# A change to a kernel

A Trainium2 kernel in Tile. Each change is traced through the code before it is run; then its result is given, and at the end why.

## The inputs

From the reference program:

~~~python
D_MODEL = 1024
BATCH = 1
SEQ = 1024
DEPTH = 2
GRID_W = 64
CTX_LEN = 256
HEAD = 64
D_RWKV = D_MODEL // 2
H_RWKV = D_RWKV // HEAD
D_CONV = D_MODEL // 4
D_FOUR = D_MODEL - D_RWKV - D_CONV
FOUR_GROUP = 64
G_FOUR = D_FOUR // FOUR_GROUP
LORA_W = 64
LORA_A = 64
LORA_G = 128
D_RWKV_IN = 3 * D_RWKV + 2 * LORA_W + 2 * LORA_A + LORA_G
RWKV_SPLITS = (D_RWKV, 2 * D_RWKV, 3 * D_RWKV, 3 * D_RWKV + LORA_W, 3 * D_RWKV + 2 * LORA_W,
               3 * D_RWKV + 2 * LORA_W + LORA_A, 3 * D_RWKV + 2 * LORA_W + 2 * LORA_A)
D_IN = D_RWKV_IN + 3 * D_CONV + D_FOUR
CONV_W = 3
N_GROUPS = 4
EXPERTS_PER_GROUP = 8
N_EXPERTS = N_GROUPS * EXPERTS_PER_GROUP
TOP_K = 2
D_EXPERT = D_MODEL // 2
MOE_BLOCK = 128
RMS_EPS = 1e-6
GN_EPS = 64e-5
kernel_name = "hybrid_rwkv7_shortconv_fourier_hmoe_dit"
_drawn_inputs = setup_inputs
def setup_inputs(seed: int = 0) -> dict:
    key = jax.random.key(seed)
    k = jax.random.split(key, 32)
    f32 = jnp.float32
    L, D = DEPTH, D_MODEL
    def nrm(i, shape, s):
        return jax.random.normal(k[i], shape, f32) * s
    return {
        "x": nrm(0, (BATCH, SEQ, D), 1.0),
        "c": nrm(1, (BATCH, D), 1.0),
        "ctx": nrm(2, (BATCH, CTX_LEN, D), 1.0),
        "c_ctx": nrm(3, (D,), 1.0),
        "ada_w": nrm(4, (L, D, 6 * D), 0.5 * D ** -0.5),
        "ada_b": nrm(5, (L, 6 * D), 0.02),
        "norm1_g": 1.0 + nrm(6, (L, D), 0.05),
        "norm2_g": 1.0 + nrm(7, (L, D), 0.05),
        "w_in": nrm(8, (L, D, D_IN), D ** -0.5),
        "mu_shift": jax.random.uniform(k[9], (L, D_RWKV_IN), f32),
        "decay_w0": jax.random.uniform(k[10], (L, 2, D_RWKV), f32, -6.0, -1.0),
        "decay_w2": nrm(11, (L, 2, LORA_W, D_RWKV), 0.5 * LORA_W ** -0.5),
        "iclr_a0": nrm(12, (L, 2, D_RWKV), 0.1),
        "iclr_a2": nrm(13, (L, 2, LORA_A, D_RWKV), 0.5 * LORA_A ** -0.5),
        "gate_g2": nrm(14, (L, LORA_G, D_RWKV), LORA_G ** -0.5),
        "k_k": 0.85 + nrm(15, (L, D_RWKV), 0.05),
        "k_a": 1.0 + nrm(16, (L, D_RWKV), 0.05),
        "r_k": nrm(17, (L, H_RWKV, HEAD), 0.1),
        "gn_w": 1.0 + nrm(18, (L, D_RWKV), 0.05),
        "gn_b": nrm(19, (L, D_RWKV), 0.02),
        "conv_w": nrm(20, (L, CONV_W, D_CONV), 0.5),
        "conv_gain": 1.0 + nrm(21, (L, D_CONV), 0.05),
        "four_gain": 1.0 + nrm(22, (L, D_FOUR), 0.05),
        "w_out": nrm(23, (L, D, D), D ** -0.5),
        "router_g_w": nrm(24, (L, D, N_GROUPS), D ** -0.5),
        "router_g_b": nrm(25, (L, N_GROUPS), 0.01),
        "router_e_w": nrm(26, (L, D, N_EXPERTS), D ** -0.5),
        "router_e_b": nrm(27, (L, N_EXPERTS), 0.01),
        "exp_gate": nrm(28, (L, N_EXPERTS, D, D_EXPERT), D ** -0.5),
        "exp_up": nrm(29, (L, N_EXPERTS, D, D_EXPERT), D ** -0.5),
        "exp_down": nrm(30, (L, N_EXPERTS, D_EXPERT, D), D_EXPERT ** -0.5),
        "final_g": 1.0 + nrm(31, (D,), 0.05),
    }
def setup_inputs(seed=0):
    import zlib
    import numpy as np
    out = dict(_drawn_inputs(seed))
    spreads = {}
    factors = {'decay_w2': 4.782,
     'iclr_a0': 5.141,
     'k_a': 2.698,
     'gn_w': 4.719,
     'gn_b': 7.865,
     'conv_gain': 3.537,
     'four_gain': 3.595,
     'router_g_b': 20.278,
     'router_e_b': 21.201,
     'norm2_g': 2.686}
    for name, (base, spread) in spreads.items():
        noise = np.random.default_rng([zlib.crc32(name.encode()), seed]).standard_normal(out[name].shape)
        drawn = base * np.exp(spread * noise) if base else spread * noise
        out[name] = __import__('jax').numpy.asarray(drawn.astype(out[name].dtype))
    for name, factor in factors.items():
        out[name] = (out[name] * factor).astype(out[name].dtype)
    return out
~~~

## The kernel

This version passes the check below. Parts that the changes do not touch are left out, as marked.

~~~python
import math
import numpy as np
from contextlib import contextmanager, nullcontext
import concourse.bass as bass
import concourse.tile as tile
import concourse.bacc as bacc
from concourse import mybir
F32 = mybir.dt.float32
F32R = mybir.dt.float32r
I32 = mybir.dt.int32
U32 = mybir.dt.uint32
AF = mybir.ActivationFunctionType
OP = mybir.AluOpType
AX = mybir.AxisListType
PSUM = bass.MemoryType.PSUM
DRAM = bass.MemoryType.DRAM
P = 128
D = 1024
L = 1024
LC = 256
T = L + LC
NT = T // P
KD = D // P
# ... lines 24 to 28 left out
C = 64
NCH = T // C
CC = math.exp(-0.5)
EPS = 1e-6
GN_EPS = 64e-5
# ... lines 34 to 40 stand in the diff
W_SCAN = (3, 3, 4)
NL, NH, NW, N2, NS = 14, 16, 9, 2, 14
HT, HC = T // 2, NCH // 2
# ... lines 44 to 49 left out
NV = _o
class Pace:
# ... lines 52 to 57 stand in the diff
            self.left = 0.0
            self.one(nullcontext())
    def start(self, stream):
        self.stream = stream
        self.cost = next(stream)
    def point(self, mm, weight):
        self.points.append((mm.ins, weight))
# ... lines 65 to 71 stand in the diff
            self.cost = self.stream.send(ctx)
        except StopIteration:
# ... lines 74 to 80 stand in the diff
        total = sum(w for _, w in points)
        for ins, w in points:
            self.left += w * n / total
            first = True
            while self.cost is not None and self.left > self.cost / 2:
                self.left -= self.cost
                self.one(self.tc.issue_after(ins) if first else nullcontext())
                first = False
    def free(self, n=1e9, until=None):
        while self.cost is not None and n > 0 and not (until and until()):
            n -= self.cost
            self.one(nullcontext())
class K:
    def __init__(self, tc, a):
        self.tc, self.nc, self.a = tc, tc.nc, a
    def vec(self, n, i=0, w=None):
        o, ww = VOFF[n]
        return self.vt[:, o + i:o + i + (w or 1)]
# ... lines 99 to 104 left out
    def wk(self, shape, dt):
        return self.sb.tile(shape, dt, name="wk", bufs=NW)
    def st(self, shape, dt):
        self.nst = (self.nst + 1) % NS
        return self.sc.tile(shape, dt, name=f"st{self.nst}", bufs=1)
# ... lines 110 to 116 stand in the diff
        first = traced[-1]
        yield
        assert self.nc.cur_bb is cur
# ... lines 120 to 126 stand in the diff
                                                                            mybir.DependencyReason.DATA), reason="in_order")
            before[i.engine] = i.name
# ... lines 129 to 132 left out
    def consts(self, pool):
        nc, a = self.nc, self.a
        self.ident = pool.tile([P, P], F32, name="ident")
# ... lines 136 to 147 left out
        self.wc = [pool.tile([P, 4, NCH], F32, name=f"wc{d}") for d in range(2)]
# ... lines 149 to 164 left out
    def ada(self, cols, wt, bt, ps, dst=None):
        nc, a = self.nc, self.a
        st = {}
# ... lines 168 to 179 left out
        def work(k, ws):
            if k == 0:
                st["ps"] = ps()
            for q, p in enumerate(part):
                nc.tensor.matmul(st["ps"][p, :], self.cc[:, k, :], ws[q // 2][:, q % 2 * 512:q % 2 * 512 + 512],
                                 start=(k == 0), stop=(k == KD - 1))
            if k < KD - 1:
                return
            b = st["b"]
            for q, (p, (l, cs)) in enumerate(zip(part, half)):
                nc.vector.tensor_tensor(b[p, :], st["ps"][p, :], b[p, :], op=OP.add)
                if dst is None:
                    nc.sync.dma_start(self.mod[l][:, cs], b[p, :])
                    continue
                pt = ps()
                for j in range(4):
                    nc.tensor.matmul(pt[:, 2 * j:2 * j + 2], b[p, j * P:(j + 1) * P], self.ident[p, p], start=True,
                                     stop=True)
                nc.vector.tensor_copy(dst[:, 4 * q:4 * q + 4].rearrange("p q s -> p (q s)"), pt[:, :8])
# ... lines 199 to 205 left out
        nc.scalar.activation(sd, ss, AF.Sqrt, bias=self.eps[:, 0:1], scale=1.0 / n)
# ... lines 207 to 209 left out
    def begin(self, l):
        tc, nc = self.tc, self.nc
        self.hp = tc.alloc_tile_pool(name="hp", bufs=1, reuse_waits="tile")
        self.hh = self.hp.tile([P, KD, T], F32R, name="hh")
        self.hl_ = self.hp.tile([P, KD, T], F32R, name="hl")
        self.n1 = tc.alloc_tile_pool(name="n1", bufs=2, reuse_waits="tile")
        self.n1p = tc.alloc_tile_pool(name="n1p", bufs=2, space=PSUM, reuse_waits="tile")
        self.am = self.n1.tile([P, 8, 2], F32, name="am", bufs=1)
        self.vt = self.vts[l]
        self.pre = {}
    def begun(self):
# ... lines 221 to 229 stand in the diff
        return wh, wl
    def scales(self):
# ... lines 232 to 235 left out
    def norm1(self, t0, xs):
        nc = self.nc
        n, w = len(xs), 1 if t0 < 2 else 0
        for k in range(KD):
# ... lines 240 to 242 left out
            hf = self.n1.tile([P, 512], F32, name="hf", bufs=3)
            if k % 2:
                nc.scalar.activation(hf[:, :n * P], ps[:, :n * P], AF.Identity, bias=self.mc[:, k, w:w + 1],
                                     scale=self.am[:, k, w:w + 1])
# ... lines 247 to 251 left out
    def start(self, x):
        nc, tc = self.nc, self.tc
        self.begin(0)
        wp = tc.alloc_tile_pool(name="ad", bufs=2, side="right", reuse_waits="tile")
        pp = tc.alloc_tile_pool(name="adp", bufs=1, space=PSUM, reuse_waits="tile")
        w_a = lambda: wp.tile([P, 1024], F32, name="w", bufs=10)
        p_a = lambda: pp.tile([P, 512], F32, name="ps", bufs=2)
        b_a = lambda: wp.tile([P, 512], F32, name="b", bufs=2)
        mc = self.ada([(0, 0), (0, D)], w_a, b_a, p_a, self.mc)
        xs = []
# ... lines 262 to 273 left out
        for t0, n in ((0, 2), (2, 4), (6, 4)):
# ... lines 275 to 278 left out
    def inproj(self, l, last):
# ... lines 280 to 283 left out
        sp = tc.alloc_tile_pool(name="ip", bufs=1, reuse_waits="tile")
        un = tc.alloc_tile_pool(name="un", bufs=1, side="right", reuse_waits="tile")
        pp = tc.alloc_tile_pool(name="ipp", bufs=1, space=PSUM, reuse_waits="tile")
        qp = tc.alloc_tile_pool(name="ipq", bufs=1, space=PSUM, reuse_waits="tile")
        up = tc.alloc_tile_pool(name="unp", bufs=1, space=PSUM, side="right", reuse_waits="tile")
        pace = Pace(tc)
        om = sp.tile([P, 15], F32, name="om")
        nc.vector.tensor_scalar(om, self.vec("mu", 0, 15), -1.0, 1.0, op0=OP.mult, op1=OP.add)
        hka = sp.tile([P, 4], F32, name="hka")
        nc.vector.tensor_scalar(hka, self.vec("ka", 0, 4), 0.5, None, op0=OP.mult)
        oka = sp.tile([P, 4], F32, name="oka")
# ... lines 295 to 307 left out
        zs = sp.tile([P, T], F32, name="zs")
        nc.gpsimd.memset(zs, 0.0)
        bk_ = [up, 2]
# ... lines 311 to 317 stand in the diff
                    for i, (w, h) in enumerate(((wh, hh), (wh, hl), (wl, hh))):
                        with (yield n / 512):
                            if ps is None:
                                ps = pp.tile([P, 512], F32, name="pb", bufs=2)
                                pace.open = True
                            mm = nc.tensor.matmul(ps[:, :n], w[:, k, :], h[:, k, c0:c0 + n], start=(k == 0 and i == 0),
                                                  stop=(k == KD - 1 and i == 2))
# ... lines 325 to 331 stand in the diff
            return un.tile([P, D], F32, name=tags[-1], bufs=2 if tags[-1] == "X" else 1)
        adas, loaded = [], []
        for c0 in (2 * D, 4 * D):
            adas += self.ada([(l, c0), (l, c0 + D)], w_a, lambda: un.tile([P, 512], F32, name="kd", bufs=2),
                             lambda: qp.tile([P, 512], F32, name="pq"))
        def between():
            while adas and len(loaded) < 3:
                loads, work = adas.pop(0)
                loaded.append((work, loads()))
            if loaded:
                work, ws = loaded.pop(0)
                work(ws)
        def evac(new):
            dst = []
            def use(ps, sl):
                if not dst:
                    dst.append(new())
                nc.scalar.activation(dst[0][:, sl], ps, AF.Copy)
# ... lines 350 to 356 stand in the diff
            zl = z[:, LC:].rearrange("p (r c) -> p r c", c=64)
            sl = zs[:, LC:].rearrange("p (r c) -> p r c", c=64)
            nc.sync.dma_start(sl[0:P:4, :, 1:], zl[0:P:4, :, :-1])
            nc.sync.dma_start(sl[1:P:4, :, :-1], zl[1:P:4, :, 1:])
            nc.sync.dma_start(zs[2:P:4, LC + 64:], z[2:P:4, LC:T - 64])
            nc.sync.dma_start(zs[3:P:4, LC:T - 64], z[3:P:4, LC + 64:])
            if ctx:
# ... lines 364 to 374 stand in the diff
            def late():
                ps = qp.tile([P, 512], F32, name="pl")
                for t in range(NT):
                    with pace.after() if t == 0 else nullcontext():
                        nc.tensor.matmul(ps[:, 2 * t:2 * t + 2], sq[:, t * P:(t + 1) * P], self.hsel2, start=True,
                                         stop=True)
                inv = sp.tile([P, NT, 2], F32, name="inv", bufs=2)
                invf = inv.rearrange("q t e -> q (t e)")
                nc.scalar.activation(invf, ps[:, :2 * NT], AF.Sqrt)
                nc.vector.tensor_scalar(invf, invf, 1e-12, None, op0=OP.max)
                nc.vector.reciprocal(invf, invf)
                invs.append(inv)
            pace.defer(Q_LATE, late)
        def heads(p, hf, k, inv):
            kk = un.tile([P, HT], F32, name="kk")
            ps = bank()
            for t in range(5):
                for e in range(2):
                    nc.tensor.matmul(ps[64 * e:64 * e + 64, t * P:(t + 1) * P],
                                     inv[:, 5 * hf + t, e:e + 1].to_broadcast([P, 64]), self.ident, start=True, stop=True)
            nc.vector.scalar_tensor_tensor(kk, k[:, hf * HT:(hf + 1) * HT], self.vec("kk", p), ps[:, :HT],
                                           op0=OP.mult, op1=OP.mult)
            return kk.rearrange("q (c t) -> q c t", t=C)
        cv = lambda t, hf: t[:, hf * HT:(hf + 1) * HT].rearrange("q (c t) -> q c t", t=C)
        flat = lambda v: v.rearrange("q c t -> q (c t)")
        def gates(p, hf, d, lw, la):
            t0 = hf * HT
            hs = slice(64 * d, 64 * d + 64)
            sg = un.tile([P, HC, C], F32, name="sg")
            aa = un.tile([P, HC, C], F32, name="aa")
            for i, (w, src, dst) in enumerate(((w2, lw, sg), (a2, la, aa))):
                ps = bank().rearrange("q (h t) -> q h t", h=2)[:, :, :320]
                for q in range(2):
                    mm = nc.tensor.matmul(ps[:, q], w[hs, p * P:(p + 1) * P],
                                          src[hs, t0 + 320 * q:t0 + 320 * (q + 1)], start=True, stop=True)
                pace.point(mm, W_GATE[i])
                nc.scalar.activation(flat(dst).rearrange("q (h t) -> q h t", h=2), ps, AF.Tanh,
# ... lines 412 to 440 stand in the diff
            else:
# ... lines 442 to 447 stand in the diff
                nc.sync.dma_start(self.prD[p][:, hf * HT:(hf + 1) * HT], flat(kds[0]))
            return ar, bk
        def attn(p, hf, d, ar, bk):
# ... lines 451 to 453 left out
            img = slice(hf * HC, (hf + 1) * HC)
            Xs = [un.tile([P, 2, HC, C], F32, name="X", bufs=2) for _ in range(2)]
            for c0, n in ((0, 4), (4, 3), (7, 3)):
# ... lines 457 to 462 left out
                pace.point(mm, W_ATTN)
                for e in range(2):
# ... lines 465 to 484 stand in the diff
                    for e in range(2):
                        h = half(e)
                        mm = nc.tensor.matmul(ps[:, e, c], left(e, c0 + c), self.ident[h, h], start=True, stop=True)
                pace.point(mm, W_ATTN)
                bt = un.tile([P, 5, P], F32, name="bt", bufs=2)
                nc.scalar.activation(bt[:, :n].rearrange("q c (e d) -> q c e d", e=2),
# ... lines 491 to 496 stand in the diff
                gt, tmp = (un.tile([P, w], F32, name=name)[:n] for w, name in ((1024, "gt"), (256, "tmp")))
            else:
                gt = new()[:n]
                gt, tmp = gt[:, :1024], gt[:, 1024:1280]
            img = self.blocks(j0, n)
            nc.sync.dma_start(gt, img)
            gt = gt.rearrange("q (i a) -> q i a", a=32)
            nc.gpsimd.memset(gt.rearrange("q s t -> q (s t)")[:, 0:1024:33], 1.0)
            for j in range(30, 0, -1):
                w = 31 - j
                tv = tmp[:, :j * w].rearrange("q (i a) -> q i a", a=w)
                eng.tensor_tensor(tv, gt[:, 0:j, j:j + 1].to_broadcast([n, j, w]),
                                  gt[:, j:j + 1, j + 1:32].to_broadcast([n, j, w]), op=OP.mult)
                eng.tensor_tensor(gt[:, 0:j, j + 1:32], gt[:, 0:j, j + 1:32], tv, op=OP.add)
            def finish():
                nc.sync.dma_start(img, gt.rearrange("q i a -> q (i a)"))
            return finish
        def merge(u, new, bank="pq"):
            p, hf, d = places[u]
# ... lines 516 to 520 left out
            for e, (r, o) in enumerate(ro):
                m = 2 * u + e
                nc.vector.memset(AM[o, :, lo], 0.0)
# ... lines 524 to 530 stand in the diff
                        with ctx:
                            nc.tensor.matmul(pq[r, c, :], AM[r, c, lo], self.ident[r, r], start=True, stop=True)
# ... lines 533 to 538 stand in the diff
                        for r, o in ro:
                            with ctx:
                                if st == 0:
# ... lines 542 to 544 left out
                            ctx = nullcontext()
                    pace.point(mm, W_MERGE)
                    for e, (r, o) in enumerate(ro):
                        if st == 0:
# ... lines 549 to 561 stand in the diff
                    for t in range(n):
                        with pace.after() if t == 0 else nullcontext():
                            nc.tensor.transpose(ps[:, t].rearrange("q e d -> q (e d)"),
                                                zo[:, (t0 + t) * P:(t0 + t + 1) * P], self.ident)
                    vt = un.tile([P, 4, 2, C], F32, name="bt", bufs=2)
                    nc.scalar.activation(vt[:, :n], ps[:, :n], AF.Copy)
# ... lines 568 to 574 stand in the diff
            z = dst[0]
            yield from project(19 + i, times(z), not last)
# ... lines 577 to 619 left out
        def fourier(i):
            f = sp.tile([P, T], F32, name="lw")
# ... lines 622 to 647 left out
                nc.tensor.matmul(ps[0:1, s * P:(s + 1) * P], pe[:, 640 + s:641 + s], cs_[0][:, 0:P], start=True, stop=True)
            xe = cs_[0][0:1, 256 * (i + 1):256 * (i + 2)].rearrange("q (s c) -> q s c", s=2)
# ... lines 650 to 669 stand in the diff
                yield from spill(i)
            yield from gate()
            ys = []
            for i in range(2):
                ys.append((yield from conv(i)))
            if bk_[1] > 1:
                yield pace.HOLD
            yield from conv_norm(ys)
            cs_.append(sp.tile([P, T], F32, name="zs"))
            nc.sync.dma_start(cs_[0][:, :256], a["dft_ch"])
            for i in range(2):
                yield from fourier(i)
        lw = []
        self.pace = pace
        units = [(p, hf, d) for p in range(2) for hf in range(2) for d in range(2)]
        units += [(p, 0, d) for p in (2, 3) for d in range(2)]
# ... lines 686 to 726 stand in the diff
        def beside():
            last_inv = inverse(14, 2, nc.gpsimd, lambda: sp.tile([P, T], F32, name="v"))
            for fin, u, n in ((inverting, 12, Q_AT[0]), (last_inv, 14, Q_AT[1])):
# ... lines 730 to 733 left out
                ms = [merge(u, lambda: sp.tile([P, T], F32, name="zs")), merge(u + 1, by_l, "pl")]
# ... lines 735 to 741 stand in the diff
            while pace.cost is not None:
                pace.feed(Q_SCAN)
# ... lines 744 to 747 left out
    def fourier2(self, last, sp, pp):
        nc, a = self.nc, self.a
        ns, nt = (1, 4) if last else (2, 5)
        xcs, st = [], {}
        def first():
# ... lines 753 to 757 left out
            st["xe"] = xe = sp.tile([1, 2, 256], F32, name="xe", bufs=1)
# ... lines 759 to 763 left out
        def finish(ps_u, v, m, n=2):
# ... lines 765 to 783 left out
            ps = pp.tile([P, 2, 256], F32, name="pl")
# ... lines 785 to 807 left out
            ps = pp.tile([P, 2, 256], F32, name="pl")
# ... lines 809 to 863 left out
        sp, pp = self.sc, self.scp
# ... lines 865 to 868 left out
        seq = [list(range(10)), [1, 0] + list(range(9, 1, -1))]
# ... lines 870 to 963 left out
    def whole(g):
        while True:
            try:
                next(g)
            except StopIteration as e:
                return e.value
    def reader(self, l):
        nc, a = self.nc, self.a
        sp, pp = self.sp, self.scp
# ... lines 973 to 1044 left out
        sp, pp = self.sp, self.pp
# ... lines 1046 to 1126 left out
        p_a = lambda: pp.tile([P, 512], F32, name="pl")
# ... lines 1128 to 1143 left out
    NOV = 18
    def router(self, last, R):
        nc, a = self.nc, self.a
        sp, pp = self.sp, self.pp
        V = nc.vector
        NOV = self.NOV
# ... lines 1150 to 1225 left out
                V.tensor_copy(R["gate"][:, t, 0:1], den[:, i])
                V.tensor_tensor(R["gate"][:, t, 1:2], den[:, i], ed[:, i], op=OP.mult)
# ... lines 1228 to 1243 left out
        def primary():
            rows(R["gat"][:, 0:NE], R["sca"][:, 0:NE], ids, 32)
        def finish():
# ... lines 1247 to 1249 left out
            ct = pp.tile([P, 32], F32, name="pl")
# ... lines 1251 to 1279 left out
            for c in range(2):
# ... lines 1281 to 1294 left out
                for i0 in range(0, m, 2):
# ... lines 1296 to 1304 left out
                    pid = pp.tile([P, NOV], F32, name="pl")
                    for i, (ro, bo) in enumerate(rb_):
                        nc.tensor.matmul(pid, ro, bo[:, :NOV], start=i == 0, stop=i == 1)
                    V.tensor_tensor(val, val, pid, op=OP.add)
# ... lines 1309 to 1315 stand in the diff
        for xg in xgs:
            nc.gpsimd.memset(xg, 0.0)
# ... lines 1318 to 1339 left out
        def turn(x, k4):
            if k4 == 0:
                x.xT = [self.wk([P, KD, P], F32R) for _ in range(2)]
            pt = pp.tile([P, 4, P], F32, name=("pl", "pm")[k4])
            for k in range(4):
                kk = k4 * 4 + k
                nc.tensor.transpose(pt[:, k, :], x.xg[:, kk * P:(kk + 1) * P], self.ident)
            self.split(x.xT[0][:, k4 * 4:k4 * 4 + 4], x.xT[1][:, k4 * 4:k4 * 4 + 4], pt)
        PASS = ((0, 0), (0, 1), (1, 0))
        def up(x, h):
# ... lines 1350 to 1353 left out
            for k in range(2):
                kk = 2 * h + k
# ... lines 1356 to 1360 left out
            x.s = self.sb.tile([P, 512], F32, name="s2", bufs=N2)
            nc.scalar.activation(x.s, x.g, AF.Sigmoid)
            nc.vector.tensor_tensor(x.s, x.s, x.g, op=OP.mult)
            nc.vector.tensor_tensor(x.s, x.s, x.u, op=OP.mult)
# ... lines 1365 to 1373 stand in the diff
            for f in range(4):
                dw = x.cut.pop(8 + f)
# ... lines 1376 to 1391 left out
        xs = {}
        def ask():
            e, i = next(asked, (None, None))
            if e is not None:
# ... lines 1396 to 1401 stand in the diff
                ask()
            x = xs[0]
            for h in range(3):
                cut(x, 2 * h, 2 * h + 1)
# ... lines 1406 to 1415 stand in the diff
                if e:
                    out(xs.pop(e - 1))
# ... lines 1418 to 1455 left out
        xts = [self.residual(xmid, t) for t in range(t0, t0 + 4)]
# ... lines 1457 to 1478 left out
    def residual(self, xmid, t):
        xt = self.wk([P, D], F32)
        self.nc.sync.dma_start(xt, xmid[t * P:(t + 1) * P, :])
        return xt
# ... lines 1483 to 1488 stand in the diff
        def row(src):
            r = self.xg()
# ... lines 1491 to 1493 left out
        xs, t0 = [], 2 if last else 0
        for t in range(2 if last else 0, NT):
# ... lines 1496 to 1502 left out
            xt = xts.pop(0) if xts else self.residual(xmid, t)
            y0 = sp.tile([P, D], F32, name="y0", bufs=5)
# ... lines 1505 to 1513 stand in the diff
            r = sp.tile([P, 1], F32, name="r")
            nc.scalar.activation(r, ss, AF.Sqrt, bias=self.eps[:, 0:1], scale=1.0 / D)
# ... lines 1516 to 1521 left out
            nc.vector.tensor_scalar(y0, xt, r, None, op0=OP.mult)
            xs.append(y0)
# ... lines 1524 to 1529 stand in the diff
    return (np.cos(ang) * scale), (np.sin(ang) * scale)
def host(inputs):
    f = lambda v: np.ascontiguousarray(np.asarray(v), dtype=np.float32)
    I = {k: np.asarray(v) for k, v in inputs.items()}
# ... lines 1534 to 1566 left out
    I = {k: np.asarray(v) for k, v in inputs.items()}
# ... lines 1568 to 1581 left out
    I = {k: np.asarray(v) for k, v in inputs.items()}
# ... lines 1583 to 1595 left out
def trace(tc, a, out):
# ... lines 1597 to 1602 left out
    k.rlD = [[dram(f"rlD{d}{e}", [NCH, P, 4, 2 * C]) for e in range(2)] for d in range(2)]
    k.abD = [dram(f"abD{d}", [NCH // 2, P, 2, 4, 2 * C]) for d in range(2)]
    k.btD = [dram(f"btD{d}", [NCH, P, 4, P]) for d in range(2)]
    k.prD, k.vT = dram("prD", [4, P, T]), dram("vT", [4, P, T])
    k.vE = [dram(f"vE{e}", [T, 256]) for e in range(2)]
    k.fD = dram("fD", [2, P, T])
    k.lgT = dram("lgT", [P, T])
# ... lines 1610 to 1615 left out
    xs = [a["x0"], dram("x1", [T, D])]
    xmid, hx = dram("xmid", [T, D]), dram("hx", [T, D])
    yb = dram("yb", [2 * T, D])
    cp = tc.alloc_tile_pool(name="const", bufs=1)
# ... lines 1620 to 1622 left out
        vts.append(cp.tile([P, NV], F32, name=f"vt{l}"))
# ... lines 1624 to 1626 left out
    R = {"gate": cp.tile([P, NT, 2], F32, name="gate"), "gat": cp.tile([P, nb], I32, name="gat"),
         "sca": cp.tile([P, nb], I32, name="sca"), "nov": cp.tile([1, 1], I32, name="nov"),
         "ovx": cp.tile([1, k.NOV], I32, name="ovx")}
    k.start(xs[0])
    for l in range(DEPTH):
        last = l == DEPTH - 1
        beside = k.inproj(l, last)
        k.sc = tc.alloc_tile_pool(name="sc", bufs=2, side="right", reuse_waits="tile")
        k.scp = tc.alloc_tile_pool(name="scp", bufs=1, space=PSUM, side="right", reuse_waits="tile")
        fill = None
        for step, _ in enumerate(k.scan(l, last)):
            if fill is None:
                if next(beside, True) is None:
                    continue
                k.sp = tc.alloc_tile_pool(name="w", bufs=2, reuse_waits="tile")
                k.lp = tc.alloc_tile_pool(name="ldp", bufs=1, reuse_waits="tile")
                k.pp = tc.alloc_tile_pool(name="wp", bufs=1, space=PSUM, reuse_waits="tile")
# ... lines 1644 to 1665 left out
        k.sc.release()
        k.sb = tc.alloc_tile_pool(name="v", bufs=2, side="right", reuse_waits="tile")
# ... lines 1668 to 1677 stand in the diff
        k.sp.release()
        if last:
            k.n1 = tc.alloc_tile_pool(name="n1", bufs=2, reuse_waits="tile")
# ... lines 1681 to 1703 left out
~~~

## The check

Each version is built for the chip and then run in the instruction-level simulator with its race detector on. The run must end, and the outputs must be finite and agree with the reference within bounds. A version can fail by a data race, a semaphore race, a deadlock, NaN or inf, wrong values, a read of memory that it has not written, or a refusal by the build. The simulator fills memory that was never written with NaN and refuses most reads of bytes that still belong to an earlier tile. Tile gives a tile its slot at its first write; tiles of one tag take their slots in the order in which the code first writes them, while other ready work may be reordered; a deadlock over slots is found when the kernel is built.

## Change 1, to the kernel above

~~~diff
--- before.py
+++ after.py
@@ -34,7 +34,8 @@
 NCK = [(0, 256), (256, 512), (768, 512)]
 SEG = [(0, LC), (LC, L)]
 W_GATE, W_ATTN, W_MERGE = (4, 16), 4, 3
-Q_FIRST, Q_UNIT, Q_TAIL, Q_SCAN, Q_LATE, Q_AT = (40, 35), ((52, 35), (49, 24)), ((40, 60, 40), (20, 60, 40)), 10, 40, (1, 8)
+Q_FIRST, Q_UNIT, Q_TAIL, Q_SCAN, Q_LATE, Q_AT = (40, 35), ((52, 35), (49, 24)), ((40, 60, 40), (20, 60, 40)), 10, 30, (1, 8)
+Q_MIX = 24
 E_AT, F_AT = (32, 3), (2, 3)
 Q_NORM = 4, 4, 0
 T_AT, R_AT = ((3, 3, 4), (2, 2, 3), (2, 1, 2)), ((7, 10), (4, 7))
@@ -52,6 +53,7 @@
     def __init__(self, tc):
         self.tc, self.points, self.left, self.later, self.last = tc, [], 0.0, [], None
         self.open = False
+        self.pinned = True
     HOLD = 1e9
     def go(self):
         if self.cost == self.HOLD:
@@ -65,7 +67,7 @@
     def defer(self, n, fn):
         self.later.append([n, fn])
     def after(self):
-        return self.tc.issue_after(self.last)
+        return nullcontext() if self.pinned else self.tc.issue_after(self.last)
     def one(self, ctx):
         cost = self.cost
         try:
@@ -74,7 +76,7 @@
             self.cost = None
         for x in self.later:
             x[0] -= cost
-        while self.later and not self.open and (self.cost is None or self.later[0][0] <= 0):
+        while self.later and (self.pinned or not self.open) and (self.cost is None or self.later[0][0] <= 0):
             self.later.pop(0)[1]()
     def feed(self, n):
         points, self.points = self.points, []
@@ -110,7 +112,7 @@
     def xg(self):
         return self.sb.tile([P, D], F32, name="xg", bufs=3)
     @contextmanager
-    def in_order(self):
+    def in_order(self, issue=False):
         tc = self.tc
         cur = self.nc.cur_bb
         traced = cur.bb.instructions
@@ -120,7 +122,7 @@
         start = next(k for k in reversed(range(len(traced))) if traced[k] is first) + 1
         before = {}
         for i in traced[start:]:
-            if i.engine == mybir.EngineType.SP:
+            if i.engine == mybir.EngineType.SP and not issue:
                 continue
             if i.engine in before:
                 tc.add_manual_dep(i, before[i.engine], mybir.DependencyInfo(mybir.DependencyClass.NoSync,
@@ -221,9 +223,13 @@
         self.n1p.release()
         self.n1.release()
     def weights(self, l, j):
+        return self.parts(self.fetch(l, j))
+    def fetch(self, l, j):
+        wr = self.hp.tile([P, KD, P], F32, name="wr")
+        self.nc.sync.dma_start(wr, self.a["w_in"][l, j])
+        return wr
+    def parts(self, wr):
         hp = self.hp
-        wr = hp.tile([P, KD, P], F32, name="wr")
-        self.nc.sync.dma_start(wr, self.a["w_in"][l, j])
         wh = hp.tile([P, KD, P], F32R, name="wh", bufs=2)
         wl = hp.tile([P, KD, P], F32R, name="wl", bufs=2)
         self.split(wh, wl, wr)
@@ -311,7 +317,8 @@
         def bank():
             return bk_[0].tile([P, 1024], F32, name="ps1", bufs=bk_[1])
         def project(j, use, ctx=True):
-            wh, wl = self.pre.pop(j) if j in self.pre else self.weights(l, j)
+            at = seq.index(j)
+            wh, wl = self.pre.pop(j)
             for c0, n in NCK if ctx else NCK[1:]:
                 ps = None
                 for k in range(KD):
@@ -325,7 +332,14 @@
                         pace.last = mm.ins
                 use(ps[:, :n], slice(c0, c0 + n))
                 pace.open = False
+                if c0 == (0 if ctx else NCK[1][0]):
+                    if at + 1 in raw:
+                        self.pre[seq[at + 1]] = self.parts(raw.pop(at + 1))
+                    if at and at + 2 < len(seq):
+                        raw[at + 2] = self.fetch(l, seq[at + 2])
                 between()
+        seq = [12, 13] + [c for p in range(4) for c in (8 + p, 4 + p, p)] + [21, 22, 14, 17, 19, 15, 18, 20, 16]
+        raw = {}
         tags = ["X", "X", "gt", "zt", "ar", "bk"]
         def w_a():
             tags.append(tags.pop(0))
@@ -350,7 +364,7 @@
             return dst, use
         def times(dst):
             return lambda ps, sl: nc.vector.tensor_tensor(dst[:, sl], dst[:, sl], ps, op=OP.mult)
-        def shifted(j, name, bufs=1, ctx=True):
+        def shifted(j, name, then, bufs=1, ctx=True):
             dst, use = evac(lambda: (un if name == "la" else sp).tile([P, T], F32, name=name, bufs=bufs))
             yield from project(j, use, ctx)
             z = dst[0]
@@ -364,11 +378,13 @@
                 nc.sync.dma_start(zs[0:P:2, 1:LC], z[0:P:2, :LC - 1])
                 nc.sync.dma_start(zs[1:P:2, :LC - 1], z[1:P:2, 1:LC])
             else:
-                nc.gpsimd.memset(z[:, :LC], 0.0)
+                nc.vector.memset(z[:, :LC], 0.0)
             ts = slice(0, T) if ctx else slice(LC, T)
-            nc.scalar.activation(z[:, ts], z[:, ts], AF.Copy, scale=om[:, j:j + 1])
-            nc.vector.scalar_tensor_tensor(z[:, ts], zs[:, ts], self.vec("mu", j), z[:, ts], op0=OP.mult, op1=OP.add)
-            return z
+            def mix():
+                nc.scalar.activation(z[:, ts], z[:, ts], AF.Copy, scale=om[:, j:j + 1])
+                nc.vector.scalar_tensor_tensor(z[:, ts], zs[:, ts], self.vec("mu", j), z[:, ts], op0=OP.mult, op1=OP.add)
+                then(z)
+            pace.defer(Q_MIX, mix)
         def norms(p, k):
             sq = sp.tile([P, T], F32, name="v")
             nc.scalar.activation(sq, k, AF.Square, scale=self.vec("kk", p))
@@ -412,29 +428,31 @@
                                      bias=wah[:, i, 4 * d + p:4 * d + p + 1], scale=0.5)
                 if i == 0:
                     nc.scalar.activation(dst, dst, AF.Copy, bias=0.5, scale=0.5)
+                yield
             rev = slice(None, None, -1) if d else slice(None)
             nc.vector.tensor_tensor_scan(flat(sg)[:, rev], rst, flat(sg)[:, rev], 0.0, op0=OP.mult, op1=OP.add)
+            return aa, sg
+        def factors(p, hf, d, k, g):
+            aa, sg = g
             E = un.tile([P, HC, C], F32, name="E")
             Ei = un.tile([P, HC, C], F32, name="Ei")
+            nc.scalar.activation(Ei, sg, AF.Exp, scale=CC)
             nc.scalar.activation(E, sg, AF.Exp, scale=-CC)
-            nc.scalar.activation(Ei, sg, AF.Exp, scale=CC)
-            return aa, E, Ei
-        def factors(p, hf, d, r, k, kk, g, kds):
-            aa, E, Ei = g
+            kd = un.tile([P, HC, C], F32, name="kd", bufs=2)
+            nc.scalar.activation(kd, aa, AF.Identity, bias=oka[:, p:p + 1], scale=hka[:, p:p + 1])
+            nc.vector.scalar_tensor_tensor(aa, aa, 1.0, Ei, op0=OP.add, op1=OP.mult)
+            nc.vector.tensor_tensor(kd, kd, cv(k, hf), op=OP.mult)
+            return aa, E, Ei, kd
+        def operands(p, hf, d, r, kk, f, kds):
+            aa, E, Ei, kd = f
             rev = slice(None, None, -1) if d else slice(None)
             e0 = 0 if d else C - 1
-            nc.vector.tensor_copy(self.wc[d][:, p, hf * HC:(hf + 1) * HC], E[:, :, e0])
-            kd = un.tile([P, HC, C], F32, name="kd", bufs=2)
-            nc.scalar.activation(kd, aa, AF.Identity, bias=oka[:, p:p + 1], scale=hka[:, p:p + 1])
-            nc.vector.tensor_tensor(kd, kd, cv(k, hf), op=OP.mult)
-            kds.append(kd)
-            nc.vector.scalar_tensor_tensor(aa, aa, 1.0, Ei, op0=OP.add, op1=OP.mult)
-            ar = un.tile([P, 2, HC, C], F32, name="ar")
             bk = un.tile([P, HC, 3, C], F32, name="bk")
+            nc.vector.scalar_tensor_tensor(bk[:, :, 1], kk[:, :, rev], 0.5, aa[:, :, rev], op0=OP.mult, op1=OP.mult)
             for e in range(2):
                 h = slice(64 * e, 64 * e + 64)
                 nc.vector.tensor_tensor(bk[h, :, 2 - 2 * e], kd[h], Ei[h], op=OP.mult)
-            nc.vector.scalar_tensor_tensor(bk[:, :, 1], kk[:, :, rev], 0.5, aa[:, :, rev], op0=OP.mult, op1=OP.mult)
+            ar = un.tile([P, 2, HC, C], F32, name="ar")
             if d == 0:
                 nc.vector.tensor_tensor(ar[:, 0, :, 1:], kk[:, :, 1:], E[:, :, :C - 1], op=OP.mult)
                 nc.vector.tensor_copy(ar[:, 0, :, 0:1], kk[:, :, 0:1])
@@ -442,6 +460,12 @@
                 nc.vector.tensor_tensor(ar[:, 0, :, 1:], kk[:, :, C - 2::-1], E[:, :, :0:-1], op=OP.mult)
                 nc.vector.tensor_copy(ar[:, 0, :, 0:1], kk[:, :, C - 1:C])
             nc.vector.tensor_tensor(ar[:, 1], cv(r, hf), E, op=OP.mult)
+            nc.vector.tensor_copy(self.wc[d][:, p, hf * HC:(hf + 1) * HC], E[:, :, e0])
+            for e in range(2):
+                h = slice(64 * e, 64 * e + 64)
+                nc.sync.dma_start(self.rlD[d][e][hf * HC:(hf + 1) * HC, h, p, :].rearrange("m q x -> q m x"),
+                                  ar[h].rearrange("q s (n c) t -> q (s n) (c t)", c=2))
+            kds.append(kd)
             if len(kds) == 2:
                 nc.vector.tensor_tensor(kds[0], kds[0], kds[1], op=OP.add)
                 nc.vector.tensor_tensor(kds[0], kds[0], cv(r, hf), op=OP.mult)
@@ -465,20 +489,19 @@
                     mv = msk[:, d, e].rearrange("q (s t) -> q s t", s=2)
                     nc.vector.tensor_tensor(Xs[e][:, :, c0:c0 + n].rearrange("q s c t -> q c s t"), ps[:, e, :n],
                                             mv[:, None].to_broadcast([P, n, 2, C]), op=OP.mult)
+                yield
             for e in range(2):
                 h, o = half(e), half(1 - e)
                 X = Xs[e]
-                sn = "q s (n c) t -> q (s n) (c t)"
-                for v, rows in ((ar[h], h), (X[o], o)):
-                    nc.sync.dma_start(self.rlD[d][e][img, rows, p, :].rearrange("m q x -> q m x"),
-                                      v.rearrange(sn, c=2))
-                nc.sync.dma_start(self.abD[d][hf * 5:hf * 5 + 5, h, 1, p, :].rearrange("n q x -> q n x"),
-                                  X[h, 1].rearrange("q (n c) t -> q n (c t)", c=2))
                 m = 2 * place[p, hf, d] + e
                 for b in range(2):
                     q = slice(32 * b, 32 * b + 32)
                     nc.sync.dma_start(self.diag(m, b), X[h, 0][q, :, q])
                 nc.sync.dma_start(self.corner(m), X[h, 0][0:32, :, 32:64])
+                nc.sync.dma_start(self.rlD[d][e][img, o, p, :].rearrange("m q x -> q m x"),
+                                  X[o].rearrange("q s (n c) t -> q (s n) (c t)", c=2))
+                nc.sync.dma_start(self.abD[d][hf * 5:hf * 5 + 5, h, 1, p, :].rearrange("n q x -> q n x"),
+                                  X[h, 1].rearrange("q (n c) t -> q n (c t)", c=2))
             for c0, n in GR:
                 ps = bank().rearrange("q (e c d) -> q e c d", e=2, d=C)
                 for c in range(n):
@@ -491,6 +514,7 @@
                                      ps[:, :, :n].rearrange("q e c d -> q c e d"), AF.Copy)
                 ch = slice(hf * HC + c0, hf * HC + c0 + n)
                 nc.sync.dma_start(self.btD[d][ch, :, p, :].rearrange("c q x -> q c x"), bt[:, :n])
+                yield
         def inverse(u0, n, eng, new=None):
             j0, n = u0 * 4 * HC, n * 4 * HC
             if new is None:
@@ -524,7 +548,7 @@
                 nc.sync.dma_start(AM[r, :, hi], self.corner(m))
                 for b, (rows, cols) in enumerate(((r, lo), (o, hi))):
                     nc.sync.dma_start(AM[rows, :, cols], self.diag(m, b))
-            def work(ctx):
+            def steps(ctx):
                 pq = qp.tile([P, 512], F32, name=bank)[:, :HC * 32].rearrange("q (u t) -> q u t", t=32)
                 for c in range(HC):
                     for r, o in ro:
@@ -533,6 +557,7 @@
                         ctx = nullcontext()
                 for r, o in ro:
                     nc.scalar.activation(XP[r], pq[r], AF.Copy)
+                yield
                 for st in range(2):
                     pq = qp.tile([P, 512], F32, name=bank)[:, :HC * 32].rearrange("q (u t) -> q u t", t=32)
                     for c in range(HC):
@@ -549,13 +574,16 @@
                             nc.scalar.activation(XP[o], pq[o], AF.Copy)
                         else:
                             nc.scalar.activation(AM[r, :, hi], pq[r], AF.Copy)
+                    if st == 0:
+                        yield
                 nc.sync.dma_start(self.abD[d][hf * 5:hf * 5 + 5, :, 0, p, :].rearrange("n q x -> q n x"),
                                   AM.rearrange("q (n c) t -> q n (c t)", c=2))
-            return work
+            return steps
         def values(p):
-            zo = yield from shifted(8 + p, "v")
-            nc.sync.dma_start(self.vT[p], zo)
-            def late():
+            def then(zo):
+                nc.sync.dma_start(self.vT[p], zo)
+                pace.defer(Q_LATE, lambda: late(zo))
+            def late(zo):
                 for t0 in range(0, NT, 4):
                     n = min(4, NT - t0)
                     ps = qp.tile([P, 512], F32, name="pl").rearrange("q (t e d) -> q t e d", e=2, d=C)
@@ -568,7 +596,7 @@
                     for e in range(2):
                         nc.sync.dma_start(self.vE[e][t0 * P:(t0 + n) * P, p * C:(p + 1) * C].rearrange(
                             "(t q) d -> q t d", q=P), vt[:, :n, e, :])
-            pace.defer(Q_LATE, late)
+            yield from shifted(8 + p, "v", then)
         def conv(i):
             dst, use = evac(lambda: sp.tile([P, T], F32, name="r", bufs=2))
             yield from project(17 + i, use, not last)
@@ -650,20 +678,26 @@
             nc.scalar.activation(xe[:, :ns].rearrange("q s c -> q (s c)"), ps[0:1, :P * ns], AF.Copy)
             nc.scalar.dma_start(self.xeD[:, :ns, i * P:(i + 1) * P], xe[:, :ns])
         def gate():
-            zo = yield from shifted(14, "v", 1, not last)
-            nc.scalar.activation(zo, zo, AF.Sigmoid)
-            nc.sync.dma_start(self.lgT, zo)
+            def then(zo):
+                nc.scalar.activation(zo, zo, AF.Sigmoid)
+                nc.sync.dma_start(self.lgT, zo)
+            yield from shifted(14, "v", then, 1, not last)
         cs_, rks, invs = [], [], []
         def streams(p):
+            ks = []
+            def key(k):
+                ks.append(k)
+                norms(p, k)
             yield from values(p)
-            k = yield from shifted(p + 4, "k", 2)
-            norms(p, k)
-            r = yield from shifted(p, "r", 2, not last)
-            rks.append((r, k))
+            yield from shifted(p + 4, "k", key, 2)
+            yield from shifted(p, "r", lambda r: rks.append((r, ks[0])), 2, not last)
         def stream():
-            lw.append((yield from shifted(12, "lw")))
-            nc.scalar.activation(lw[0], lw[0], AF.Tanh)
-            lw.append((yield from shifted(13, "la")))
+            def decay(z):
+                nc.scalar.activation(z, z, AF.Tanh)
+                lw.append(z)
+            raw[2] = self.fetch(l, seq[2])
+            yield from shifted(12, "lw", decay)
+            yield from shifted(13, "la", lw.append)
             for p in range(4):
                 yield from streams(p)
             for i in range(2):
@@ -686,41 +720,68 @@
         places = units + [(p, 1, d) for d in (1, 0) for p in (2, 3)]
         units += [(p, 1, d) for p in (2, 3) for d in (1, 0)]
         place = {v: i for i, v in enumerate(places)}
-        pace.start(stream())
-        pace.free(until=lambda: rks and invs)
-        pace.free(Q_FIRST[last])
-        zt = lambda: un.tile([P, 1024], F32, name="zt")
         x2 = lambda: un.tile([P, 1024], F32, name="X", bufs=2)
         by_l = lambda: sp.tile([P, T], F32, name="lw")
-        prev, merging = None, None
-        for u, (p, hf, d) in enumerate(units):
-            pace.free(until=lambda: len(rks) > p and len(invs) > p)
-            if merging:
-                merging(pace.after())
-                merging = None
-            g = gates(p, hf, d, *lw)
-            if prev is not None:
-                attn(*prev)
-            if u % 2 == 0:
-                kk, kds = heads(p, hf, rks[p][1], invs[p]), []
-            prev = (p, hf, d) + factors(p, hf, d, *rks[p], kk, g, kds)
-            if u % 3 == 0 and u:
-                if u > 3:
+        with self.in_order(True):
+            pace.start(stream())
+            pace.free(until=lambda: rks and invs)
+            pace.free(Q_FIRST[last])
+            n = Q_UNIT[last][0] / 52
+            def go(steps, *share):
+                for k in share:
+                    next(steps, None)
+                    pace.free(k * n)
+            merging, inverting = None, None
+            g_ = gates(*units[0], *lw)
+            go(g_, 7, 7)
+            g = self.whole(g_)
+            for u, (p, hf, d) in enumerate(units):
+                n = Q_UNIT[last][u > 9] / 52
+                pace.free(until=lambda: len(rks) > p and len(invs) > p)
+                r, k = rks[p]
+                a_ = attn(*units[u - 1], *ops) if u else iter(())
+                go(a_, 5)
+                f = factors(p, hf, d, k, g)
+                go(a_, 5, 5)
+                next(a_, None)
+                if u % 3 == 0 and u and u < 15:
+                    if inverting:
+                        inverting()
+                    inverting = inverse(u - 3, 3, nc.gpsimd)
+                elif u == 15:
                     inverting()
+                pace.free(5 * n)
+                if u % 2 == 0:
+                    kk, kds = heads(p, hf, k, invs[p]), []
+                    pace.free(2 * n)
+                go(a_, 4)
+                ops = operands(p, hf, d, r, kk, f, kds)
+                if merging:
+                    m = merging(nullcontext())
+                    go(m, 6, 6)
+                    self.whole(m)
+                else:
+                    pace.free(12 * n)
+                merging = merge(u - 6, lambda: un.tile([P, 1024], F32, name="zt")) if 6 <= u < 15 else None
                 if u < 15:
-                    inverting = inverse(u - 3, 3, nc.gpsimd)
+                    g_ = gates(*units[u + 1], *lw)
+                    go(g_, 7, 7)
+                    g = self.whole(g_)
                 else:
-                    inverting = inverse(12, 2, nc.vector, by_l)
-            if 6 <= u < 15:
-                merging = merge(u - 6, zt)
-            pace.feed(Q_UNIT[last][u > 9])
-        attn(*prev)
-        mg = [merge(9 + i, new, ("pq", "pl")[i % 2]) for i, new in enumerate((x2, x2, lambda: un.tile([P, 1024], F32, name="bk")))]
-        pace.feed(Q_TAIL[last][0])
-        pace.free(Q_TAIL[last][1])
-        for m in mg:
-            m(pace.after())
-        pace.free(Q_TAIL[last][2])
+                    pace.free(14 * n)
+            a_ = attn(*units[15], *ops)
+            go(a_, 5, 5, 5, 5, 5)
+            self.whole(a_)
+            inverting = inverse(12, 2, nc.vector, by_l)
+            mg = [merge(9 + i, new, ("pq", "pl")[i % 2]) for i, new in
+                  enumerate((x2, x2, lambda: un.tile([P, 1024], F32, name="bk")))]
+            pace.free(30)
+            for m in mg:
+                m = m(nullcontext())
+                go(m, 6, 6)
+                self.whole(m)
+            pace.free(30)
+        pace.pinned = False
         pace.points = []
         up.release()
         un.release()
@@ -735,7 +796,7 @@
                 pace.feed(Q_SCAN)
                 yield
                 for m in ms:
-                    m(pace.after())
+                    self.whole(m(pace.after()))
             qp.release()
             bk_[:] = [tc.alloc_tile_pool(name="ips", bufs=1, space=PSUM, reuse_waits="tile"), 1]
             pace.go()
@@ -1309,7 +1370,7 @@
                     yield
             rows(R["gat"][:, NE:], R["sca"][:, NE:], val, NOV)
         return route, primary, finish
-    def experts(self, l, hx, yb, R, finish, xmid, t0):
+    def experts(self, l, hx, yb, R, primary, finish, xmid, t0):
         nc, tc, a = self.nc, self.tc, self.a
         sp, pp = self.sp, self.pp
         xgs = [self.xg() for _ in range(3)]
@@ -1365,9 +1426,9 @@
         def turned(x):
             pt = pp.tile([P, 4, P], F32, name="pm")
             x.h = self.wk([P, 2, 4, P], F32R)
+            for f in range(4):
+                nc.tensor.transpose(pt[:, f, :], x.s[:, f * P:(f + 1) * P], self.ident)
             for f2 in (slice(0, 2), slice(2, 4)):
-                for f in range(f2.start, f2.stop):
-                    nc.tensor.transpose(pt[:, f, :], x.s[:, f * P:(f + 1) * P], self.ident)
                 self.split(x.h[:, 0, f2], x.h[:, 1, f2], pt[:, f2])
         def down(x):
             x.y = [pp.tile([P, 512], F32, name="pA", bufs=2) for _ in range(2)]
@@ -1396,6 +1457,7 @@
                 load(xs[e], i)
         late = finish()
         with self.in_order():
+            primary()
             for e in range(3):
                 xs[e] = slot(e)
             for _ in range(NL // 2):
@@ -1406,10 +1468,10 @@
                 ask()
             turn(x, 0)
             turn(x, 1)
-            turn(xs[1], 0)
             up(x, 0)
             cut(x, 6, 7)
             ask()
+            turn(xs[1], 0)
             cut(xs[1], 0)
             for e in range(NE):
                 x, n1, n2 = xs[e], xs.get(e + 1), xs.get(e + 2)
@@ -1483,6 +1545,7 @@
     def combine(self, l, last, xmid, yb, R, xout, xts):
         nc, a = self.nc, self.a
         sp, sb = self.n1, self.sb
+        pp = self.tc.alloc_tile_pool(name="cmb", bufs=1, space=PSUM, side="right", reuse_waits="tile")
         rw_ = {}
         if not last:
             self.scales()
@@ -1505,9 +1568,15 @@
             nc.sync.dma_start(y0, yb[t * P:(t + 1) * P, :])
             y1 = sp.tile([P, D], F32, name="y1", bufs=3)
             nc.sync.dma_start(y1, yb[T + t * P:T + (t + 1) * P, :])
-            nc.scalar.activation(y0, y0, AF.Copy, scale=R["gate"][:, t, 0:1])
-            nc.vector.scalar_tensor_tensor(y0, y1, R["gate"][:, t, 1:2], y0, op0=OP.mult, op1=OP.add)
-            nc.gpsimd.tensor_tensor(y0, y0, rw_[w], op=OP.mult)
+            dg = sb.tile([P, 512], F32, name="s2", bufs=N2)[:, :2 * P].rearrange("q (c t) -> q c t", c=2)
+            for c in range(2):
+                nc.scalar.activation(dg[:, c], self.ident, AF.Copy, scale=R["gate"][:, t, c:c + 1])
+            ps = pp.tile([P, D], F32, name="sum", bufs=2)
+            for n in range(2):
+                fs = slice(n * 512, (n + 1) * 512)
+                for c, y in enumerate((y0, y1)):
+                    nc.tensor.matmul(ps[:, fs], dg[:, c], y[:, fs], start=c == 0, stop=c == 1)
+            nc.vector.tensor_tensor(y0, ps, rw_[w], op=OP.mult)
             nc.vector.tensor_tensor(xt, xt, y0, op=OP.add)
             ss = sp.tile([P, 1], F32, name="ss")
             nc.scalar.activation(y1, xt, AF.Square, accum_out=ss)
@@ -1524,6 +1593,7 @@
             if t % 2:
                 self.norm1(t0, xs)
                 t0, xs = t + 1, []
+        pp.release()
 def dft(n, scale):
     k = np.arange(n)
     ang = 2 * np.pi * ((k[:, None] * k[None, :]) % n) / n
@@ -1668,10 +1738,9 @@
         route, primary, finish = k.router(last, R)
         with tc.issue_after(k.last_load):
             k.outproj(l, last, xs[l], xmid, hx, readout, ots, route)
-        primary()
         k.lp.release()
         k.lp = tc.alloc_tile_pool(name="lde", bufs=1, reuse_waits="tile")
-        xts = k.experts(l, hx, yb, R, finish, xmid, 2 if last else 0)
+        xts = k.experts(l, hx, yb, R, primary, finish, xmid, 2 if last else 0)
         k.scp.release()
         k.pp.release()
         k.lp.release()
~~~

### Trace

1. The diff, hunk by hunk.
 - Constants: `Q_LATE` 40 to 30, new `Q_MIX = 24`.
 - `Pace`: `pinned` makes `after()` a null context and lets deferred work run while a bank is open.
 - `in_order(issue)`: SP instructions can also be chained.
 - `weights` is split into `fetch` (tag `wr`) and `parts` (`wh`, `wl`).
 - `project`: weights come only from `self.pre`, refilled through `raw` and `seq`.
 - `shifted`: the mix is deferred and ends with `then(z)`; the memset moves to VectorE.
 - `gates`, `attn` and `merge` become generators; `factors` is split from `operands`; the first `rlD` store moves into `operands`.
 - `values`, `gate`, `streams`, `stream`: tags `v`, `k`, `r`, `lw`, `la` are handled in callbacks.
 - Unit loop: rewritten with `go` and `pace.free`, inside `self.in_order(True)`.
 - `experts`: `primary()` moves inside, the transposes are grouped, and `turn(xs[1], 0)` moves later.
 - `combine`: diagonals in tag `s2`, a PSUM pool `cmb` of two [128,1024] fp32 tiles, and matmuls in place of scaling.

2. Weight prefetch. `seq` has 2 + 12 + 9 = 23 entries. `raw` starts with key 2 only, so `self.pre.pop(12)` and `pop(13)` need entries made in left-out lines, which this step does not guess at. At `at = 1`, after the first chunk, `parts(raw.pop(2))` takes the `wh`/`wl` slots of column 12, whose matmuls are already traced, and then `fetch` of entry 3 reuses `wr` after `parts` read it. At a middle trip, `at = 8`, `parts` fills entry 9 and `fetch` entry 10. At `at = 21`, 23 < 23 is false, so no fetch runs past the list, while entry 22 is already in `raw`. The printed stream order 12, 13, then 8+p, 4+p, p matches `seq`. Closed for the printed lines.

3. Does the next shift's DMA into the single `zs` come before a deferred mix reads it? A full projection has 24 matmuls per chunk, with `yield n / 512`: 24 × 0.5 + 24 + 24 = 60. Without the context it is 48. The mix is due after 24, counted from the last matmul, whose own cost of 1 is subtracted in `one`, so it runs about 23 into the next projection. Both 48 and 60 exceed that. `zs` closes.

4. Tag `v` has one slot. For p = 0 the value projection ends at stream position 180. Its mix is traced at 203 and its `late` at 233. The key projection ends at 240, its mix is at 263, and `norms` first writes `sq` there, after the reader at 233. The norm's `late` is at 293, before the next `v` evacuation at 312. This tag closes as well.

5. Are the `k` slots released before they are wanted again? `shifted(p + 4, "k", key, 2)` gives two, so k of p = 2 needs the slot of p = 0, and k of p = 3 that of p = 1. The projections of columns 12 and 13 take 0 to 120. Projection 4+p then starts at 180 + 180p, and its first `use(ps[:, :n], ...)`, which first writes the tile, is traced 12 later:
 - p = 2: 540 + 12 = 552.
 - p = 3: 720 + 12 = 732.

6. The unit positions on that same scale, for layer 0 (`last` false). `pace.free(until=lambda: rks and invs)` stops when r of p = 0 is appended: its projection ends at 300, so 323 (`invs` was filled at 293). `Q_FIRST[0]` = 40 gives 363, and the first `gates` with shares 7, 7 gives 377. `n = 52 / 52 = 1` while u ≤ 9.
 An even unit spends 5 + 10 + 5 + 2 + 4 + 12 + 14 = 52, and an odd one 50. Unit starts are u0 377, u1 429, u2 479, u3 531, u4 581, u5 633, u6 683, u7 735. The `until` at u4 adds nothing: `rks[1]` is filled at 503 and `invs[1]` at 473. A merge at u7 starts after the point of interest.

7. The last reader of each k is `nc.vector.tensor_tensor(kd, kd, cv(k, hf), op=OP.mult)` in `factors`, called after `go(a_, 5)`, hence at offset 5.
 - p = 0, last unit u3: 536, before 552. This reuse is ordered well.
 - p = 1, last unit u7 = (1, 1, 1): 740, after 732.
 So the first evacuation of k for p = 3 is traced during u6's closing `go(g_, 7, 7)` (721 to 735), while u7's `factors` still has to read k of p = 1.

8. Could rounding in `free` reverse that? Costs are 0.5 in groups of 24 and 1 otherwise, and the shares here are integers, so no drift builds up; an overshoot would only advance the stream further. A one-unit error in where the mix falls also leaves the gap of 8 standing.

9. Could the reader simply be scheduled before the evacuation? Both lie inside `with self.in_order(True)`, which adds a dependency between consecutive traced instructions of each engine.
 - The evacuation is `nc.scalar.activation(dst[0][:, sl], ps, AF.Copy)` on ScalarE. It waits for a `k` slot: p = 2 holds one (its readers are u8 and later), and p = 1 the other until its u7 read.
 - That VectorE read needs `kd`, written by `nc.scalar.activation(kd, aa, AF.Identity, ...)`, also ScalarE, traced at 740 and so chained behind the evacuation at 732.
 The circle is: evacuation, slot release, VectorE multiply, ScalarE `kd`, evacuation. No semaphore arrangement or slot choice breaks it. The old code had no `in_order` around this loop, so ScalarE could be reordered there.

10. Tag `r` on the same scale: p = 3 evacuates at 792. The last read of p = 1 is u7's `operands` at 735 + 5 + 10 + 5 + 4 = 759. That order holds, so `k` is the tag that breaks.

11. Tag `kd` is shared with the ada bias tiles. There are 2 × 8 ada items at one `between` per chunk, about 5.3 projections, so they end near 320, before the first `factors` at 382. Not a second cycle.

12. `combine`: the diagonal is built from `self.ident` and the gate in SBUF, both written earlier. Each matmul writes 512 fp32 columns, one 2 KiB bank, as the Trainium skill's page "PSUM — Partial Sum Buffer" requires. The two matmuls of a half run start then stop before the next half uses another bank. VectorE reads one PSUM operand, which that page allows. No fault there. In `experts`, `pt` is filled by all four transposes before either split reads it.

13. Ranking: the slot cycle of steps 5 to 9 stands in layer 0 on every schedule, because trace order fixes both sides, and it is met while the kernel is built. Nothing else printed fails before it. What remains uncertain is left-out code, such as the code that seeds `self.pre`. The forecast is a deadlock over the two `k` slots at the projection of column 7 against unit 7's `factors`.

Verdict before the run: it deadlocks (chance of passing: 12 in 100).

### Result

The version deadlocked.

~~~text
DeadlockException: Deadlock detected!
Tile zs_6048 (needed by I-6049, InstMemset from kernel.py::547) is waiting for a slot of tag 'zs' (without tag= or offset=, a tile's tag is its name) of pool 'ip' (bufs=1); all of that tag's slots are held by zs_593.
Tile k_2857 (needed by I-2858, InstActivation from kernel.py::363) is waiting for a slot of tag 'k' (without tag= or offset=, a tile's tag is its name) of pool 'ip' (bufs=2); all of that tag's slots are held by k_1383, k_2107.
Tile wr_2863 (needed by I-2864, InstDMACopy from kernel.py::229) is waiting for a slot of tag 'wr' (without tag= or offset=, a tile's tag is its name) of pool 'hp' (bufs=1); all of that tag's slots are held by wr_2579.
Tile ps1_2913 (needed by I-2914, InstMatmult from kernel.py::485) is waiting for a slot of tag 'ps1' (without tag= or offset=, a tile's tag is its name) of pool 'unp' (bufs=2); all of that tag's slots are held by ps1_2872, ps1_2896.
If the tiles on a line above must be live at the same time, raise bufs= for their tag or give some of them another tag.
  line 1769, in kernel: with tile.TileContext(nc, schedule_with_timeline_sim=True) as tc:
~~~

## Trying a fix

Steps 5 to 9 found it: k_2857 is column 7's evacuation (`kernel.py::363`), k_1383 and k_2107 belong to p = 1 and p = 2. The repair tried here traces reads before slot reuse. The same slip meets `conv(0)`: its `r` evacuation, near 1032, precedes unit 13's `operands`, near 1066.

~~~diff
--- before.py
+++ after.py
@@ -55,4 +55,5 @@
         self.open = False
         self.pinned = True
+        self.need = self.reads = 0
     HOLD = 1e9
     def go(self):
@@ -90,5 +91,5 @@
                 first = False
     def free(self, n=1e9, until=None):
-        while self.cost is not None and n > 0 and not (until and until()):
+        while self.cost is not None and n > 0 and self.reads >= self.need and not (until and until()):
             n -= self.cost
             self.one(nullcontext())
@@ -690,5 +691,7 @@
                 norms(p, k)
             yield from values(p)
+            pace.need = 8 * (p - 1) - 1
             yield from shifted(p + 4, "k", key, 2)
+            pace.need = 8 * (p - 1)
             yield from shifted(p, "r", lambda r: rks.append((r, ks[0])), 2, not last)
         def stream():
@@ -704,4 +707,5 @@
                 yield from spill(i)
             yield from gate()
+            pace.need = 32
             ys = []
             for i in range(2):
@@ -743,4 +747,5 @@
                 go(a_, 5)
                 f = factors(p, hf, d, k, g)
+                pace.reads += 1
                 go(a_, 5, 5)
                 next(a_, None)
@@ -757,4 +762,5 @@
                 go(a_, 4)
                 ops = operands(p, hf, d, r, kk, f, kds)
+                pace.reads += 1
                 if merging:
                     m = merging(nullcontext())
~~~

Count 15 comes after unit 7's `factors`, 16 after its `operands`, 32 after unit 15's, so column 7, the last `r` and `conv` each start behind the reads that free their slots, in both layers. No `until` in the unit loop needs a held projection. Tile sizes and slot counts stay as they were. The risk lies in left-out tags, likely that of `spill`, and in later hunks that the first deadlock hid. Chance of passing: 57 in 100.

The patched version passed the check.

The patched version was not run on a chip, but its pass confirms the cure of the `k` cycle. "its `r` evacuation, near 1032, precedes unit 13's `operands`, near 1066" is wrong for layer 0: unit 13 starts near 1005 and reads near 1024. The 1032 also guesses at `spill`'s left-out lines. In layer 1 the read falls near 970, and the write at 960 if `spill` leaves out the context or at 984 if it does not, so a hold may be needed there. A hold to count 28, after unit 13's `operands`, would cover that reuse; `pace.need = 32` adds more order than needed, giving up `conv`'s overlap with the last units; the `r` holds were not tested alone.

## Why change 1 failed

The rule that decides the case is that a tile waits for a free slot of its tag, so the last read of the old tile must not depend on the new tile's first write. The message gives the slot rule; the chain of each engine comes from `in_order`. Before the change this loop stood outside `in_order`, and ScalarE's ready work could be reordered.

On a chip. The build stops while the instructions are being ordered, so no program exists and nothing reaches a chip.

The trace in hindsight. Steps 5 to 9 decided it, and they hold. The recount gives the same numbers: 60 per full projection, unit starts 377 to 735, `r` at 792 against 759, and `kd` clear by 382.

The message does not name the key's p or the unit, so step 7's pair is the likely reading of it. The trace counted layer 0 only. In layer 1 the write falls at 696 and the read near 723, so the same cycle stood there, wider by about 20.

Step 2's seeding of `self.pre` rested on left-out lines, and the patched version, with the same code there, passed. Steps 3, 4, 10, 11 and 12 named no second fault, and the pass shows none. Step 10 did not carry tag `r` on to `conv(0)`; in layer 0 the recount leaves about 8 there, between 1024 and 1032, if the left-out `spill` costs two full projections, and in layer 1 the order is open.

To carry over. When a change puts an in-order chain around a loop that interleaves a producing stream with its consumers by fixed shares, place each reuse of a tag with few slots and the last read of the tile it replaces on one scale, in every layer. If the reuse comes first on an engine, and the last read depends on later work of that engine, the build deadlocks.
